# A change to a kernel

A Trainium2 kernel in Tile. Each change is traced through the code before it is run; then its result is given, and at the end why.

## The inputs

From the reference program:

~~~python
D_MODEL = 1024
BATCH = 1
SEQ = 512
DEPTH = 1
GRID_W = 64
CTX_LEN = 256
GLA_HEADS = 4
GLA_DK = 64
GLA_DV = 128
GLA_KEY = GLA_HEADS * GLA_DK
GLA_VAL = GLA_HEADS * GLA_DV
GLA_RANK = 16
GLA_CHUNK = 64
GATE_NORMALIZER = 16.0
POOL_WINDOWS = (2, 4, 8, 16)
POOL_GROUPS = 4
POOL_CH = 128
POOL_WIDTH = POOL_GROUPS * POOL_CH
N_BRANCHES = 2
N_EXPERTS = 16
D_EXPERT = 1024
EC_CAPACITY = 2
EPS = 1e-6
CTX_COLS = (GLA_KEY, GLA_VAL, GLA_RANK, GLA_RANK)
N_CTX_COLS = GLA_KEY + GLA_VAL + 2 * GLA_RANK
ALL_COLS = (N_CTX_COLS, GLA_KEY, GLA_VAL, POOL_WIDTH, N_BRANCHES * D_MODEL)
D_IN = N_CTX_COLS + GLA_KEY + GLA_VAL + POOL_WIDTH + N_BRANCHES * D_MODEL
DEPTH_2 = 2
HEAD_DIM = 64
ROPE_THETA = 10000.0
NORM_EPS = 1e-6
QUERY_BLOCK = 128
N_MEM = 256
SWA_HEADS = 8
SWA_KV_HEADS = 2
SWA_WINDOW = 128
NSA_HEADS = 8
NSA_KV_GROUPS = 2
NSA_CMP_BLOCK = 32
NSA_CMP_STRIDE = 16
NSA_SEL_BLOCK = 64
NSA_N_SEL = 16
NSA_WINDOW = 512
NSA_FORCE_BONUS = 1e4
MLA_HEADS = 8
N_BRANCH = 3
def setup_inputs(seed=0):
    out = dict(first_inputs(seed))
    for name, value in second_inputs(seed + 1).items():
        if name != "x":
            out[name + "_2"] = value
    return out
def setup_inputs(seed=0):
    import zlib
    import numpy as np
    out = dict(_drawn_inputs(seed))
    spreads = {}
    factors = {'ctx': 2.72,
     'c_ctx': 3.761,
     'norm1_g': 6.382,
     'norm2_g': 7.023,
     'b_decay': 6.935,
     'gla_norm_g': 8.0,
     'swa_sinks_2': 5.187,
     'nsa_pe_k_2': 8.0,
     'nsa_pe_v_2': 2.712,
     'mla_q_norm_2': 4.65,
     'mla_kv_norm_2': 2.802,
     'norm_xattn_2': 3.425}
    for name, (base, spread) in spreads.items():
        noise = np.random.default_rng([zlib.crc32(name.encode()), seed]).standard_normal(out[name].shape)
        drawn = base * np.exp(spread * noise) if base else spread * noise
        out[name] = jnp.asarray(drawn.astype(out[name].dtype))
    for name, factor in factors.items():
        out[name] = (out[name] * factor).astype(out[name].dtype)
    return out
~~~

## The kernel

This version passes the check below. Parts that the changes do not touch are left out, as marked.

~~~python
from contextlib import ExitStack
import concourse.bass as bass
import concourse.tile as tile
from concourse import mybir
F32 = mybir.dt.float32
F32R = mybir.dt.float32r
I32 = mybir.dt.int32
U8 = mybir.dt.uint8
AF = mybir.ActivationFunctionType
ALU = mybir.AluOpType
AX = mybir.AxisListType.X
P = 128
T = 512
NT = 4
CT = 256
D = 1024
ND = 8
EPS = 1e-6
NEG = -1e30
class Kern:
    def __init__(self, tc, a, out):
        self.tc, self.nc, self.a, self.out = tc, tc.nc, a, out
    NG, NF, NP = 10, 3, 8
    def bank(self, tag, bufs):
        return self.psum.tile([P, 512], F32, tag=tag, name=tag, bufs=bufs)
    def hi_lo(self, src, hi, lo, scale=None):
        nc = self.nc
        if scale is None:
            nc.scalar.copy(hi, src)
            nc.vector.tensor_tensor(lo, src, hi.bitcast(F32), op=ALU.subtract)
        else:
            nc.scalar.activation(hi, src, AF.Copy, scale=scale)
            nc.vector.scalar_tensor_tensor(lo, src, scale, hi.bitcast(F32), op0=ALU.mult, op1=ALU.subtract)
# ... lines 34 to 39 left out
    def piece(self, src, q, t=None):
        if t is None:
            t = self.ring.tile([P, 2, D], F32, tag="pc", name="pc", bufs=self.NP)
        self.nc.sync.dma_start(t, src[q * 256:(q + 1) * 256, :].rearrange("(k p) c -> p k c", p=P))
        return t
# ... lines 45 to 54 left out
    def mm3(self, ps, w, x, ks, start=True, stop=True):
# ... lines 56 to 61 left out
    def proj_T(self, ps, w, c, M, x, n0, N, nk, start=True, stop=True, k0=0):
# ... lines 63 to 68 left out
    def proj_tok(self, ps, w, c, C, x, n0, nk, start=True, stop=True, k0=0):
# ... lines 70 to 96 left out
        ps = self.bank(self.pst, 2)
# ... lines 98 to 104 left out
        ps = self.bank(self.pst, 2)
# ... lines 106 to 111 left out
        nc, sp = self.nc, self.sp
# ... lines 113 to 143 left out
        ps = self.bank(*(("pv", 1) if name in ("cols0", "cols1") else (self.pst, 2)))
# ... lines 145 to 147 left out
    def run(self):
        tc, nc, a = self.tc, self.nc, self.a
        with tc.tile_pool(name="cst", bufs=1, reuse_waits="tile") as self.cst, tc.tile_pool(name="dr0", bufs=1, space=bass.MemoryType.DRAM) as self.dram0, ExitStack() as self.late:
# ... lines 151 to 153 left out
            self.fill, self.side, self.kvd = [], [], [self.dram0.tile([8, P, 512], F32, name=f"kv{l}") for l in range(2)]
            self.xT = cst.tile([P, ND, T], F32, name="xT")
            self.ident = self.const("k_ident")
            self.ones = cst.tile([P, P], F32, name="ones")
# ... lines 158 to 163 left out
        src = self.a[name]
# ... lines 165 to 167 left out
    def block1(self):
        tc, nc, a = self.tc, self.nc, self.a
        with tc.tile_pool(name="wp", bufs=1, reuse_waits="tile") as self.wp, tc.tile_pool(name="b1", bufs=1, reuse_waits="tile") as self.sp, tc.tile_pool(name="dr1", bufs=1, space=bass.MemoryType.DRAM) as self.dram:
            self.wps = [self.wp]
            with tc.tile_pool(name="psA", bufs=1, space=bass.MemoryType.PSUM, reuse_waits="tile") as self.psum:
# ... lines 173 to 178 left out
        with tc.tile_pool(name="ring", bufs=1, reuse_waits="tile") as self.ring, tc.tile_pool(name="moe", bufs=1, reuse_waits="tile") as self.sp:
            self.moe()
    def ada_start(self):
        nc, sp = self.nc, self.sp
# ... lines 183 to 189 left out
        self.hi_lo(cc, ch[:, 0], ch[:, 1])
        self.ch = ch.rearrange("p z i k -> p (z i) k")
        self.ada01 = self.cst.tile([P, 2, 16], F32, name="ada01")
    def ada_first(self, n):
        nc, sp = self.nc, self.sp
        w = self.a["ada_w"][0]
        ps = self.bank("s", 2)
        for q in range(4):
# ... lines 198 to 203 left out
            if q % 2:
                w2 = self.wtiles(2, 512)
                self.hi_lo(raw, *w2)
            for i in range(2):
                k = 2 * q + i
                for z, t in enumerate(w2):
# ... lines 210 to 213 left out
        nc.scalar.copy(row, ps[:4, :])
        ps = self.bank("s", 2)
# ... lines 216 to 219 left out
        c = slice(4 * n, 4 * n + 4)
# ... lines 221 to 227 left out
    def ada_part(self, n, sp):
# ... lines 229 to 242 left out
        ps = self.bank("t", 2)
        for m in range(4):
            nc.tensor.matmul(ps[:, m:m + 1], acc[:, m * P:(m + 1) * P], self.ones[:, 0:1], start=True, stop=True)
        c = slice(4 * n, 4 * n + 4)
# ... lines 247 to 253 left out
    def modulated(self, xr, N, i, hi, lo, ks):
        nc = self.nc
        a, sh = self.ada01[:, i, 8:16], self.ada01[:, i, 0:8]
        for k in ks:
            u = self.tmp("u")[:, :N]
            nc.vector.tensor_scalar(u, xr[:, k], a[:, k:k + 1], sh[:, k:k + 1], op0=ALU.mult, op1=ALU.add)
            self.hi_lo(u, hi[:, k], lo[:, k])
    def mixer1(self):
        tc, nc, a, sp = self.tc, self.nc, self.a, self.sp
        hx = tuple(sp.tile([P, ND, T], F32R, name=f"hx{i}") for i in range(2))
        og = tuple(sp.tile([P, 4, T], F32R, tag=f"og{i}", name="og", bufs=1) for i in range(2))
        W = a["w_in"][0]
# ... lines 266 to 268 left out
        with tc.tile_pool(name="gla0", bufs=1, reuse_waits="tile") as gp:
# ... lines 270 to 278 left out
            with tc.tile_pool(name="b1c", bufs=1, side="right", reuse_waits="tile") as cp:
# ... lines 280 to 293 left out
                w = self.wload(W, 0, ND, 768, 32)
                for z, o, N in both:
                    ps = self.bank("mm", 3)
# ... lines 297 to 300 left out
                for b in range(2):
                    w = self.wload(W, 0, ND, b * P, P)
                    self.ada_part(1 + b, cp)
                    for z, o, N in both:
                        ps = self.bank("mm", 3)
                        self.proj_T(ps[:, :N], w, 0, P, z, 0, N, ND)
                        for s in range(2):
                            src = ps[s * 64:s * 64 + 64, :N]
                            nc.scalar.copy(kd[2 * b + s][0:64, o:o + N], src)
                            nc.vector.tensor_copy(kd[2 * b + s][64:128, o:o + N], src)
                for c in range(2):
                    w = [self.wload(W, q * 512, 4, 256 + c * 256, 256) for q in range(2)]
                    for t in range(6):
                        z, n0 = (hx, t * P) if t < 4 else (hc, (t - 4) * P)
                        ps = self.bank("mm", 3)
                        for q in range(2):
                            self.proj_tok(ps[:, :256], w[q], 0, 256, z, n0, 4, start=q == 0, stop=q == 1, k0=4 * q)
                        (nc.scalar.copy if t % 2 else nc.vector.tensor_copy)(vt[:, t, c * 256:c * 256 + 256], ps[:, :256])
                    self.ada_part(3 + c, cp)
            with tc.tile_pool(name="gla", bufs=1, reuse_waits="tile") as gp:
                self.gla(gp, hx, kd, vt, la, og)
                for g in range(4):
                    w = self.wload(W, 0, ND, 1568 + g * P, P)
                    ps = self.bank("mm", 3)
                    self.proj_T(ps, w, 0, P, hx, 0, T, ND)
                    u = self.gate_tile()
                    nc.scalar.copy(u, ps)
# ... lines 328 to 331 left out
        self.cstb = self.late.enter_context(tc.tile_pool(name="cstb", bufs=1, side="right", reuse_waits="tile"))
        with tc.tile_pool(name="pm", bufs=1, side="right", reuse_waits="tile") as mo:
            pm = tuple(mo.tile([P, 4, T], F32R, name=f"pm{i}") for i in range(2))
            with tc.tile_pool(name="mo", bufs=1, side="right", reuse_waits="tile") as mo:
                y0 = mo.tile([P, ND, T], F32, name="ya")
                self.fill = [lambda f=f: self.after(f) for f in gates[self.NG:]] + [lambda c=c: self.merge(0, c, og, hx, y0) for c in range(ND)]
                with tc.tile_pool(name="plp", bufs=1, reuse_waits="tile") as pp:
# ... lines 339 to 341 left out
                self.pump(len(self.fill))
                xs = [sp.tile([P, 2, D], F32, tag=f"og{i}", name="xs", bufs=1) for i in range(2)]
# ... lines 344 to 348 left out
                for c in range(ND):
                    self.merge(1, c, pm, hx, y0)
        self.hhs, self.pres, self.mr = ExitStack(), ExitStack(), ExitStack()
        right = lambda stack, name: stack.enter_context(tc.tile_pool(name=name, bufs=1, side="right", reuse_waits="tile"))
# ... lines 353 to 359 stand in the diff
    def gate_tile(self):
        return self.sp.tile([P, T], F32, tag="gate", name="gate", bufs=3)
    def after(self, f):
        with self.tc.issue_after(self.mark):
            f()
    def out_gate(self, hx, j, c):
        nc = self.nc
        w = self.wload(self.a["w_in"][0], 0, ND, 2080 + j * D + c * P, P)
        ps = self.bank("mm", 3)
        self.proj_T(ps, w, 0, P, hx, 0, T, ND)
        g = self.gate_tile()
        nc.scalar.activation(g, ps, AF.Tanh, scale=0.5)
        nc.sync.dma_start(self.gd[j][c], g)
    def merge(self, j, c, src, y, y0):
# ... lines 374 to 377 left out
        ps = self.bank("mm", 3)
# ... lines 379 to 383 left out
        nc.vector.scalar_tensor_tensor(t, g, 1.0, ps, op0=ALU.add, op1=ALU.mult)
        nc.gpsimd.tensor_tensor(t, t, y0[:, c], op=ALU.add)
        self.hi_lo(t, y[0][:, c], y[1][:, c], scale=0.5)
    def mixer1_out(self, y, xs, ep, freq, mem):
        nc, a = self.nc, self.a
        E, mp = 16, self.mrp
# ... lines 390 to 392 left out
        ps = self.bank("t", 2)
# ... lines 394 to 398 left out
        nc.scalar.activation(st[:, 0], self.ones[:, 0:NT], AF.Exp)
        psr = self.bank("pv", 1)
        acc = self.sp.tile([P, 512], F32, tag="acc", name="acc", bufs=1)
        def rows(j):
# ... lines 403 to 406 left out
            nc.scalar.copy(t, pt)
            return t
        ahead = rows(0)
        for j in range(ND):
            w = self.wload(a["w_out"][0], 0, ND, j * P, P)
            ps = self.bank("mm", 3)
# ... lines 413 to 420 left out
                nc.tensor.transpose(ps[:, t * P:(t + 1) * P], self.xT[:, j, t * P:(t + 1) * P], self.ident)
            c = slice(j * P, (j + 1) * P)
            self.hi_lo(ps.rearrange("p (t c) -> p t c", c=P), *(h[:, :, c] for h in self.hh))
            if j < 4:
# ... lines 425 to 432 stand in the diff
        ps = self.bank("t", 2)
        for t in range(NT):
            nc.tensor.transpose(ps[:, t * E:(t + 1) * E], lg[:, t * P:(t + 1) * P], self.ident[:E, :E])
        s3 = ps[:, :NT * E].rearrange("p (t e) -> p t e", e=E)
# ... lines 437 to 441 left out
        nc.vector.tensor_tensor(aff, aff, st[:, 0].unsqueeze(2).to_broadcast(B), op=ALU.subtract)
# ... lines 443 to 446 left out
        ps = self.bank("t", 2)
# ... lines 448 to 452 left out
        self.hi_lo(rt, self.rr[:, 0], self.rr[:, 1])
    def decays(self, cp, la, rT, upb):
        nc = self.nc
        es = []
        for t in range(6):
            ps = self.bank("mm", 3)
            nc.tensor.matmul(ps, rT[:, t * P:(t + 1) * P], upb, start=True, stop=True)
            if t % 2 == 0:
                two = cp.tile([P, D], F32, tag="tm4", name="tm", bufs=4)
# ... lines 462 to 464 left out
            es.append(e)
            if t % 2:
                nc.scalar.activation(two, two, AF.Exp, scale=-1.0)
        for t, e in enumerate(es):
            nc.scalar.activation(e, e, AF.Ln, bias=1.0)
            nc.gpsimd.tensor_tensor(la[:, t], la[:, t], e, op=ALU.subtract)
    def gla(self, gp, hx, kd, vt, la, og):
        nc, a, sp = self.nc, self.a, self.sp
        W = a["w_in"][0]
# ... lines 474 to 481 left out
        for h in range(4):
            b, s = divmod(h, 2)
            if s == 0:
                w = self.wload(W, 0, ND, 800 + b * P, P)
                psq = self.bank("mm", 3)
                self.proj_T(psq, w, 0, P, hx, 0, T, ND)
                qs = []
                for s2 in range(2):
# ... lines 490 to 493 left out
                    qs.append(qd)
            qd = qs[s]
            hc = slice(h * P, h * P + P)
# ... lines 497 to 499 left out
            for o, n in ((0, NT), (T, 2)):
# ... lines 501 to 509 left out
                nc.scalar.copy(B, ps[:, :N])
# ... lines 511 to 513 left out
                for d, last in ((0, 63), (1, 0)):
                    r = slice(64 * d, 64 * d + 64)
                    nc.vector.tensor_copy(dec[r, c0:c0 + 2 * n], E3[r, :, last])
                if o == 0:
                    nc.vector.tensor_tensor(q1, qd, E, op=ALU.mult)
                    for d, mid in ((0, 31), (1, 32)):
                        r = slice(64 * d, 64 * d + 64)
                        nc.vector.tensor_tensor(M3[r], B3[r], B3[r, :, mid:mid + 1].to_broadcast([64, 2 * n, 64]), op=ALU.subtract)
# ... lines 522 to 529 left out
                for d, last in ((0, 63), (1, 0)):
                    r = slice(64 * d, 64 * d + 64)
                    nc.vector.tensor_tensor(M3[r], B3[r, :, last:last + 1].to_broadcast([64, 2 * n, 64]), B3[r], op=ALU.subtract)
# ... lines 533 to 536 left out
            for g, n in ((0, 4), (4, 2)):
# ... lines 538 to 540 left out
                (nc.scalar.copy if g else nc.vector.tensor_copy)(
# ... lines 542 to 544 left out
            for t0, n in ((0, 4), (4, 2)):
                for s in range(2):
                    r = slice(64 * s, 64 * s + 64)
# ... lines 548 to 550 left out
                    (nc.scalar.copy if s else nc.vector.tensor_copy)(
# ... lines 552 to 554 left out
            def step(dst, src, n, r):
                nc.vector.scalar_tensor_tensor(dst[r], src[r], dec[r, n:n + 1], kv[r, n], op0=ALU.mult, op1=ALU.add)
            seq = []
            for d in range(2):
                r = slice(64 * d, 64 * d + 64)
# ... lines 560 to 563 left out
                for n in cn[1:-1]:
                    one.append((Sc, src, n, r))
                    src = Sc
                one.append((S[:, xn[0]], src, cn[-1], r))
                for n, m in zip(xn[:-1], xn[1:]):
                    one.append((S[:, m], S[:, n], n, r))
                seq.append(one)
# ... lines 571 to 574 left out
            for d in range(2):
                ps = self.bank("s", 2)
                r = slice(64 * d, 64 * d + 64)
                for t in range(NT):
                    tt = slice(t * P, (t + 1) * P)
                    self.mark = nc.tensor.matmul(ps[:, tt], k3[r, tt], q2[r, tt], start=True, stop=True).ins
# ... lines 581 to 587 left out
            w = self.wload(W, 0, ND, 1056 + h * P, P)
            psg = self.bank("mm", 3)
# ... lines 590 to 594 left out
            for t in range(NT):
                tt = slice(t * P, (t + 1) * P)
# ... lines 597 to 608 left out
            self.hi_lo(o, og[0][:, h], og[1][:, h], scale=0.5)
    def pool_branch(self, pp, pm):
# ... lines 611 to 613 left out
        def means(g):
# ... lines 615 to 628 left out
            self.hi_lo(pt, *ut)
# ... lines 630 to 635 left out
            nc.vector.tensor_tensor(m, m, u, op=ALU.subtract)
            mh = st[g] = [pp.tile([P, T], F32R, tag=f"mh{i}", name="mh", bufs=2) for i in range(2)]
            self.hi_lo(m, *mh)
        def groups(g):
            mh = st.pop(g)
            wg = self.wload(a["pool_w"][0, g], 0, 1, 0, P)
            ps = self.bank("mm", 3)
            self.mm3(ps, tuple((lambda k, t=t: t[:, 0, :]) for t in wg), ((lambda k: mh[0]), (lambda k: mh[1])), [(0, 0)])
            self.hi_lo(ps, pm[0][:, g], pm[1][:, g], scale=self.c1["pool_scale"][:, g:g + 1])
# ... lines 645 to 650 left out
    def moe(self):
        tc, nc, a, sp = self.tc, self.nc, self.a, self.sp
        E, CAP = 16, 64
# ... lines 654 to 663 left out
                slot[:, t, 4 * g:4 * g + 4].unsqueeze(2).to_broadcast([P, 4, CAP]), op=ALU.is_equal)
        wgt = sp.tile([CAP, E], F32, name="wgt")
        affs = sp.tile([P, NT, 48], F32R, name="affs")
        nc.gpsimd.memset(affs.bitcast(F32), 0.0)
# ... lines 668 to 675 stand in the diff
                nc.vector.max(out=m8, in_=aT)
                nc.vector.match_replace(out=aT, in_to_replace=m8, in_values=aT, imm_value=-1.0)
            nc.vector.tensor_scalar(aT, aT, 0.0, None, op0=ALU.is_lt)
            ps = self.bank("t", 2)
            for t in range(NT):
                nc.tensor.transpose(ps[:, t * E:(t + 1) * E], aT[:, t * P:(t + 1) * P], self.ident[:E, :E])
            mk = mp.tile([P, NT, E], F32, name="mk")
            nc.vector.tensor_copy(mk, ps[:, :NT * E].rearrange("p (t e) -> p t e", e=E))
# ... lines 684 to 690 stand in the diff
            for t in range(1, NT):
                nc.vector.tensor_tensor(slot[:, t:NT], slot[:, t:NT], tot[:, t - 1:t].to_broadcast([P, NT - t, E]), op=ALU.add)
# ... lines 693 to 699 stand in the diff
            fill = []
            lp = ohT = None
            def pump(n=1):
                for f in fill[:n]:
                    f()
                del fill[:n]
            def gather(g):
                t4 = mp.tile([P, 4, ND, CAP], F32, tag="xg", name="xg", bufs=2)
                gc = slice(g * 256, (g + 1) * 256)
                banks = (("x", 1), ("y", 2), ("u", 2)) if g == 0 else (("x", 1),)
                r = mp.tile([P, 256], F32, tag="rg", name="rg", bufs=1)
                ps = [None]
                for j in range(4):
                    xg[4 * g + j] = t4[:, j]
                def factors():
                    p = self.bank(*banks[-1])
                    for z in range(2):
                        for t in range(NT):
                            nc.tensor.matmul(p[:, :256], self.rr[:, z, t:t + 1].to_broadcast([P, P]), oh[:, t, gc],
                                             start=z + t == 0, stop=z == 1 and t == NT - 1)
                    nc.scalar.copy(r, p[:, :256])
                def chunk(k):
                    if k % 2 == 0 or g == 0:
                        ps[0] = self.bank(*banks[k % len(banks)])
                    o = ps[0][:, (k % 2) * 256:(k % 2) * 256 + 256]
                    for i in range(2):
                        for t in range(NT):
                            nc.tensor.matmul(o, hh[i][:, t, k * P:(k + 1) * P], oh[:, t, gc],
                                             start=i + t == 0, stop=i == 1 and t == NT - 1)
                    u = mp.tile([P, 256], F32, tag="xu", name="xu", bufs=2)
                    nc.vector.scalar_tensor_tensor(u, o, self.a2[:, k:k + 1], r, op0=ALU.mult, op1=ALU.mult)
                    nc.scalar.activation(t4[:, :, k, :], u.rearrange("p (e s) -> p e s", s=CAP), AF.Identity, bias=self.sh2[:, k:k + 1])
                return [factors] + [lambda k=k: chunk(k) for k in range(ND)]
            def slots():
                def turn(p):
                    ps = self.bank("sc", 1)
                    for t in range(NT):
                        nc.tensor.transpose(ps[:, t * P:(t + 1) * P], oh[:, t, p * P:(p + 1) * P].bitcast(F32), self.ident)
                    (nc.scalar.copy if p % 2 else nc.vector.tensor_copy)(ohT[:, p], ps)
                def weights(i):
                    ps = self.bank("sc", 1)
                    for t in range(NT):
                        nc.tensor.matmul(ps[:48, :], affs[:, t, :], oh[:, t, i * 512:(i + 1) * 512], start=t == 0, stop=t == NT - 1)
                    lo = mp.tile([E, 512], F32, tag="half", name="half", bufs=2)
                    nc.scalar.copy(lo, ps[32:48, :])
                    al = mp.tile([E, 512], F32, tag="gs", name="gs", bufs=2)
                    nc.vector.tensor_tensor(al, ps[0:E, :], lo, op=ALU.add)
                    pt = self.bank("sc", 1)
                    for e in range(8):
# ... lines 749 to 755 stand in the diff
                    for k in range(2):
                        c = 2 * q + k
                        for side in range(2):
# ... lines 759 to 764 stand in the diff
            def whole(ps, tag):
                b = mp.tile([CAP, 512], F32, tag="half", name="half", bufs=2)
                nc.scalar.copy(b, ps[64:128, :])
                s = mp.tile([CAP, 512], F32, tag=tag, name=tag, bufs=2)
                nc.vector.tensor_tensor(s, ps[0:64, :], b, op=ALU.add)
# ... lines 770 to 782 stand in the diff
                    nc.vector.tensor_tensor(u, u, g, op=ALU.mult)
                    acts[e].append(u)
            def turn(e):
                psT = self.bank("x", 1)
                for h, g in enumerate(acts.pop(e)):
# ... lines 788 to 793 left out
            def half(src, x, h):
                ps = self.bank("y", 2)
                for q in range(2):
                    t = self.ring.tile([P, 2, D], F32, tag="pc", name="pc", bufs=self.NP).rearrange("p a c -> p (a c)")
                    t = t.rearrange("p (k c) -> p k c", c=512)
                    nc.sync.dma_start(t, src[q * 512:(q + 1) * 512, h * 512:(h + 1) * 512].rearrange("(k p) c -> p k c", p=P))
                    for k in range(4):
                        c = 4 * q + k
                        s = 64 * (c % 2)
# ... lines 803 to 811 stand in the diff
                r = slice(64 * s, 64 * s + 64)
                for h in range(2):
                    y = whole(yps[h] if yps else half(W, x, h), "yo")
                    c = slice(h * 512, h * 512 + 512)
                    nc.vector.tensor_scalar(y, y, wgt[:, e:e + 1], None, op0=ALU.mult)
                    nc.scalar.copy(ys[p][0][r, c], y)
                    nc.vector.tensor_tensor(ys[p][1][r, c], y, ys[p][0][r, c].bitcast(F32), op=ALU.subtract)
            def scatter(ps_):
                def chunk(k):
                    ps = self.bank(*(("x", 1), ("g", 2), ("sc", 1), ("u", 2))[k % 4]) if ps_[0] == 7 else self.bank("sc", 1)
                    n = 0
                    for p in ps_:
                        for i in range(2):
                            nc.tensor.matmul(ps, ys[p][i][:, k * P:(k + 1) * P], ohT[:, p, :], start=n == 0, stop=n == 2 * len(ps_) - 1)
# ... lines 826 to 842 stand in the diff
                    down(e - 1)
                    if e in (4, 8, 12):
                        fill += scatter([e // 2 - 2, e // 2 - 1])
                    elif e in (14, 16):
                        fill += scatter([e // 2 - 1])
                if e < E:
                    turn(e)
            pump(len(fill))
        self.pres.close()
        self.hhs.close()
    def unit(self, name, dt=F32R):
        return self.sp.tile([P, 512], dt, tag="un", name=name, bufs=self.NU)
    def tmp(self, name, dt=F32):
        return self.sp.tile([P, 512], dt, tag="tm", name=name, bufs=5)
    def block2(self):
        tc, nc, a = self.tc, self.nc, self.a
        self.NU = 42
        self.pst = "pt"
        with (
            tc.tile_pool(name="wp2", bufs=1, reuse_waits="tile") as self.wp,
            tc.tile_pool(name="cst2", bufs=1, reuse_waits="tile") as self.cst,
            tc.tile_pool(name="b2", bufs=1, reuse_waits="tile") as self.sp,
            tc.tile_pool(name="dr2", bufs=1, space=bass.MemoryType.DRAM) as self.dram,
            tc.tile_pool(name="psD", bufs=1, space=bass.MemoryType.PSUM, reuse_waits="tile") as self.psum,
        ):
            self.wps = [self.wp]
            tabs = []
            for i in range(4):
                t = self.cst.tile([P, T], F32, name=f"rope{i}")
                nc.scalar.dma_start(t, self.roped[i])
                tabs.append(t)
# ... lines 874 to 877 left out
    def pump(self, n):
        for f in self.fill[:n]:
            f()
            if self.side:
                self.side.pop(0)()
        self.fill = self.fill[n:]
    def share(self, slots):
        self.pump(-(-len(self.fill) // slots))
    def constants2(self):
# ... lines 887 to 890 left out
        self.g2 = [{n: cols[:, off[l * 6 + i]:] for i, n in enumerate(names)} for l in range(2)]
# ... lines 892 to 938 left out
    def memory_rows(self):
# ... lines 940 to 946 left out
        nc.vector.tensor_scalar(s, s, 1.0 / D, EPS, op0=ALU.mult, op1=ALU.add)
# ... lines 948 to 951 left out
    def memory(self, tms, i):
        nc = self.nc
        g, g1 = (self.g2[l]["norm_mem_2"] for l in range(2))
        if i == 0:
            self.hm = self.mrp.tile([P, ND, 256], F32, name="hm")
        ps = self.bank("t", 2)
        m = [self.tmp("m", F32R) for _ in range(2)]
        for s in range(2):
            k, c = 2 * i + s, slice(256 * s, 256 * s + 256)
            for t in range(2):
                nc.tensor.transpose(ps[:, s * 256 + t * P:s * 256 + (t + 1) * P], tms[t][:, k * P:(k + 1) * P], self.ident)
            nc.vector.tensor_scalar(self.hm[:, k], ps[:, c], g[:, k:k + 1], None, op0=ALU.mult)
            self.hi_lo(ps[:, c], *(h[:, c] for h in m), scale=g1[:, k:k + 1])
# ... lines 965 to 969 left out
    def norm_add(self, n, k, x, square=True):
        g, acc, h = n
        hi, lo = self.unit("nh"), self.unit("nl")
        self.hi_lo(x, hi, lo, scale=g[:, k:k + 1])
        h[0].append(hi)
        h[1].append(lo)
# ... lines 976 to 978 left out
        return self.sp.tile([P, T], F32, tag="rstd", name="rstd", bufs=2)
    def norm_end(self, n):
        r = self.rtile()
        self.rstd(n[1], D, T, r)
        return n[2], r
    def first_norm(self):
# ... lines 985 to 990 left out
        for k in range(ND):
            q = slice(32 * (k % 4), 32 * (k % 4) + 32)
# ... lines 993 to 998 left out
            for ps, s in zip(psr, (sq, sg)):
                nc.tensor.matmul(ps[q, :], self.ones[:, 0:32], s, start=k < 4, stop=k > 3)
        rows = [self.tmp("row") for _ in range(2)]
        nc.scalar.copy(rows[0], psr[0])
        nc.vector.tensor_copy(rows[1], psr[1])
        ps = self.bank("pt", 2)
# ... lines 1005 to 1008 left out
        nc.vector.tensor_scalar(v, ps[:, :8], 1.0 / D, None, op0=ALU.mult)
# ... lines 1010 to 1020 left out
        self.fill += self.mem_kv(1, range(4), True)
        self.pump(4)
        self.side = [lambda k=k: keep(k) for k in range(ND)]
        return n[2], r, xd
    def mmT(self, ps, w, c, M, x, ks, start=True, stop=True, w0=0):
        nc = self.nc
        n = len(ks)
        for i, k in enumerate(ks):
# ... lines 1029 to 1032 left out
    def block128(self, src, c0, x, nk=ND, tag="mm"):
        w = self.wload(src, 0, nk, c0, P)
        ps = self.bank(tag, 2)
        self.mmT(ps, w, 0, P, x, range(nk))
        return ps
    def scaled(self, ps, r, name="sc"):
        t = self.tmp(name)
        self.nc.vector.tensor_tensor(t, ps, r, op=ALU.mult)
        return t
    def rope(self, ps, i, r=None):
# ... lines 1043 to 1052 left out
        (nc.vector if r is None else nc.gpsimd).tensor_tensor(t1, ps, cos, op=ALU.mult)
# ... lines 1054 to 1085 left out
        return self.sp.tile([P, n], F32, tag=name, name=name, bufs=4)
# ... lines 1087 to 1119 left out
    def causal_values(self, p, v, O, start=True, stop=True):
# ... lines 1121 to 1127 left out
        first = start
        for i, (blocks, uses) in enumerate(groups):
            f = self.flip([blk(*b) for b in blocks])
            for n, (c0, c1, j, o) in enumerate(uses):
                for z in range(2):
                    nc.tensor.matmul(O[:, o:o + c1 - c0], v[j], f[z][:, c0:c1], start=first,
                                     stop=stop and i == 2 and n == 1 and z == 1, skip_group_check=True)
                    first = False
# ... lines 1136 to 1203 left out
    def layer(self, l, h, r, xd):
        nc, a, xT, g = self.nc, self.a, self.xT, self.g2[l]
        W = a["w_in_2"][l]
        fill = self.fill
# ... lines 1208 to 1265 left out
            t = self.sp.tile([P, 512], F32, tag="gt", name="gl", bufs=3)
# ... lines 1267 to 1299 left out
                        nc.tensor.transpose(pt[:, t * P:(t + 1) * P], m["pc"][gr][:, t * P:(t + 1) * P], self.ident)
# ... lines 1301 to 1314 left out
        self.fill += [lambda: pair(1)] + b1[0:1] + [lambda: pair(2)] + b1[1:2] + [lambda: pair(3)] + b1[2:]
# ... lines 1316 to 1327 left out
        if l == 0:
            self.fill += self.mem_kv(1, range(4, 8))
        h, r = self.cross(l, h, r)
        return self.ffn(l, h, r)
    def gate(self, W, h, r, b, c):
        t = self.sp.tile([P, 512], F32, tag="gt", name="gt", bufs=3)
        self.nc.vector.tensor_tensor(t, self.block128(W, 2744 + b * D + c * P, h), r, op=ALU.mult)
        self.nc.scalar.activation(t, t, AF.Tanh, scale=0.5)
        return t
    def branch(self, l, b, c, g, o, y=None):
        nc, xT = self.nc, self.xT
        W = self.a[("w_br_a_2", "w_br_b_2", "w_br_c_2")[b]][l]
        ps = self.block128(W, c * P, o, 4)
# ... lines 1341 to 1344 left out
        nc.vector.scalar_tensor_tensor(t, g, 1.0, ps, op0=ALU.add, op1=ALU.mult)
        nc.gpsimd.tensor_tensor(xT[:, c], xT[:, c], t, op=ALU.add)
        if b == 2:
            hi, lo = self.unit("yh"), self.unit("yl")
            self.hi_lo(xT[:, c], hi, lo, scale=0.5)
            y[0].append(hi)
            y[1].append(lo)
    def misc(self, W, h, r, kpd):
        nc = self.nc
        raw = self.wp.tile([P, 1024], F32, tag="wr", name="wr", bufs=3)[:, :512].rearrange("p (k c) -> p k c", c=64)
        for c0, c1, s0 in ((0, 32, 2712), (32, 56, 2048)):
            nc.sync.dma_start(raw[:, :, c0:c1], W[:, s0:s0 + c1 - c0].rearrange("(k p) c -> p k c", p=P))
        nc.gpsimd.memset(raw[:, :, 56:64], 0.0)
        w = self.wp.tile([P, 1024], F32R, tag="wh", name="wh", bufs=2).rearrange("p (k c) -> p k c", c=P)
        self.hi_lo(raw, w[:, :, 0:64], w[:, :, 64:128])
        ps = self.bank("mm", 2)
# ... lines 1361 to 1363 left out
        t, f = self.tmp("mt"), self.tmp("mf")
        nc.scalar.copy(t[0:64], ps[64:128])
# ... lines 1366 to 1382 left out
        self.hi_lo(t1[0:32], kp[0][0:32], kp[1][0:32])
# ... lines 1384 to 1386 left out
    def compress(self, l, W, h, r):
# ... lines 1388 to 1394 left out
        for i in range(2):
            ps = self.block128(W, 1280 + i * P, h)
            x = self.sp.tile([P, 528], F32, tag="cx", name="cx", bufs=1)
            for g in range(2):
                gr = slice(64 * g, 64 * g + 64)
# ... lines 1400 to 1417 left out
            if i == 0:
                nc.tensor.matmul(po[0:64, 0:64], w2, zz, start=True, stop=True)
                for g in range(2):
                    for s in range(2):
                        self.hi_lo(po[0:64, g * 32:g * 32 + 32], *(bd[g][q][64 * s:64 * s + 64, 32 * s:32 * s + 32] for q in range(2)), scale=0.0625)
            else:
                nc.tensor.matmul(po[0:64, 0:64], zz, w2, start=True, stop=True)
                for g in range(2):
                    for hh in range(4):
                        rr = slice(32 * hh, 32 * hh + 32)
                        self.hi_lo(po[g * 32:g * 32 + 32, 0:64], vz[g][rr, hh, 0:64], vz[g][rr, hh, 64:128], scale=0.5)
        return bd, vz
    def cmp_probs(self, ps, gate, gr):
        nc = self.nc
        B = [P, NT, 4, 32]
        e = self.unit("pc", F32)
# ... lines 1434 to 1439 left out
        nc.vector.tensor_tensor(e3, e3, m.unsqueeze(2).to_broadcast([P, 16, 32]), op=ALU.subtract)
# ... lines 1441 to 1448 left out
    def mla_pe(self, l, ql, ped):
        nc, a = self.nc, self.a
        for g in range(2):
            w = self.wtiles(3, P)
            for k0, n in ((0, 2), (2, 1)):
                r4 = self.wraw(a["mla_w_q_b_2"][l], k0 * P, n, g * 384, 384).rearrange("p k (h e) -> p k h e", e=96)
                self.hi_lo(r4[:, :, :, 64:96], *(t[:, k0:k0 + n].rearrange("p k (h e) -> p k h e", e=32) for t in w))
            ps = self.bank("mm", 2)
# ... lines 1457 to 1459 left out
            self.hi_lo(q, *pe, scale=96 ** -0.5)
            for z in range(2):
                nc.sync.dma_start(ped[g, z], pe[z].bitcast(F32))
    def mla_pair(self, l, pp, ql, kl, ped, kpd, out):
# ... lines 1464 to 1472 left out
        self.hi_lo(r4[:, :, :, 0:64], *(t.rearrange("p k (h e) -> p k h e", e=64) for t in w))
        ps = self.bank("mm", 2)
        self.mmT(ps, w, 0, P, ql, range(3))
        for s in range(2):
            self.hi_lo(ps[64 * s:64 * s + 64], tiles[s][0][0:64], tiles[s][1][0:64], scale=96 ** -0.5)
# ... lines 1478 to 1480 left out
        self.hi_lo(r4[:, :, :, 0:64], *(t.rearrange("p k (h e) -> p k h e", e=64) for t in wk))
        self.hi_lo(r4[:, :, :, 64:128], *(t.rearrange("p k (h e) -> p k h e", e=64) for t in wv))
        ps = self.bank("mm", 2)
        self.mmT(ps, wk, 0, P, kl, range(2))
        for s in range(2):
            self.hi_lo(ps[64 * s:64 * s + 64], tiles[s][2][0:64], tiles[s][3][0:64])
        ps = self.bank("mm", 2)
        for t in range(NT):
            tt = slice(t * P, (t + 1) * P)
# ... lines 1490 to 1492 left out
                nc.tensor.matmul(ps[:, tt], kl[1][k][:, tt], wv[0][:, k, :], start=False, stop=k == 1)
        p4 = ps.rearrange("p (t h d) -> p t h d", h=2, d=64)
        for s in range(2):
            v = self.unit("mv").rearrange("p (t d) -> p t d", d=P)
# ... lines 1497 to 1522 stand in the diff
        hm = ([], [])
        d = self.kvd[l]
        def start():
            for i in range(4):
                for z in range(2):
                    m = self.unit("mh")
                    nc.sync.dma_start(m.bitcast(F32), self.memd[:, z, i])
                    hm[z].extend(m[:, 256 * s:256 * s + 256] for s in range(2))
        def part(i):
            raw = self.wraw(W, 0, ND, i * P, P)
            w = self.wtiles(ND, P)
            nc.scalar.copy(w[0], raw)
            (nc.gpsimd if pool else nc.vector).tensor_tensor(w[1], raw, w[0].bitcast(F32), op=ALU.subtract)
            ps = self.bank("mm", 2)
            self.mmT(ps[:, :256], w, 0, P, hm, range(ND))
            t = self.sp.tile([P, 512], F32R, tag="gt", name="xkv", bufs=3)
            if i < 4:
                self.hi_lo(ps[:, :256], t[:, 0:256], t[:, 256:512])
            else:
                f = self.tmp("xv")
                nc.scalar.copy(f[:, :256], ps[:, :256])
# ... lines 1544 to 1546 left out
                self.hi_lo(pt[:, :256], t[:, 0:256], t[:, 256:512])
            nc.sync.dma_start(d[i], t.bitcast(F32))
        return [start] + [lambda i=i: part(i) for i in parts]
    def cross(self, l, h, r):
# ... lines 1551 to 1554 left out
        for i in range(8):
            t = self.unit("xkv")
            nc.sync.dma_start(t.bitcast(F32), self.kvd[l][i])
            kv.append(t.rearrange("p (n c) -> p n c", n=2))
        out = ([], [])
        def query(hd, tag="mm"):
            q = self.unit("xq"), self.unit("xql")
            self.hi_lo(self.scaled(self.block128(a["w_xq_2"][l], hd * P, h, tag=tag), r), *q, scale=sc)
            return q
        def probs(hd, q):
# ... lines 1565 to 1567 left out
            for u in range(2):
                s = self.bank("s", 2)
                c = slice(2 * u, 2 * u + 2)
                for i in range(2):
                    t = 2 * u + i
                    o, tt = s[:, i * 256:(i + 1) * 256], slice(t * P, (t + 1) * P)
# ... lines 1574 to 1584 left out
        def values(hd, p):
            vt = kv[4 + hd]
            O = self.bank("o", 2)
            for j in range(2):
                f = self.flip([p[t][:, j * P:(j + 1) * P] for t in range(NT)])
                c = slice(j * P, (j + 1) * P)
# ... lines 1591 to 1594 left out
            self.hi_lo(O, hi, lo)
            out[0].append(hi)
            out[1].append(lo)
# ... lines 1598 to 1608 left out
        for j in range(ND):
            ps = self.block128(a["w_xo_2"][l], j * P, out, 4, tag="s" if j % 4 > 1 else "mm")
# ... lines 1611 to 1613 left out
    def ffn(self, l, h, r):
        nc, a, xT = self.nc, self.a, self.xT
        F = 2816
        W, Wd = a["w_gate_up_2"][l], a["w_down_2"][l]
# ... lines 1618 to 1620 left out
        for f0, nf in ((0, 13), (13, 9)):
            act = ([], [])
            for f in range(f0, f0 + nf):
                pg = self.block128(W, f * P, h)
                pu = self.block128(W, F + f * P, h, tag="s")
# ... lines 1626 to 1631 left out
                self.hi_lo(t, hi, lo, scale=0.5)
                act[0].append(hi)
                act[1].append(lo)
# ... lines 1635 to 1651 left out
    def finish(self, j):
        nc, sp, x = self.nc, self.sp, self.xT
# ... lines 1654 to 1656 left out
        if j % 4 == 0:
            self.fps = [self.bank("mm" if t < 2 else "s", 2) for t in range(NT)]
        g = self.tmp("xg")
        nc.scalar.activation(g, x[:, j], AF.Copy, scale=self.cf[:, j:j + 1])
        self.sq_acc(self.facc, x[:, j], j == 0, T)
        c = slice((j % 4) * P, (j % 4 + 1) * P)
        for t in range(NT):
            nc.tensor.transpose(self.fps[t][:, c], g[:, t * P:(t + 1) * P], self.ident)
        if j == 3:
            for t in range(NT):
                (nc.scalar.copy if t % 2 else nc.vector.tensor_copy)(self.ot[t][0], self.fps[t])
        if j == ND - 1:
            y = self.inv_rms(self.facc, D, NT)
# ... lines 1670 to 1677 left out
def constants():
# ... lines 1679 to 1686 left out
    for w in (2, 4, 8, 16):
        n = [np.minimum(np.arange(s) + w // 2, s) - np.maximum(np.arange(s) - w // 2, 0) for s in (8, 64)]
        cnt.append((n[0][:, None] * n[1][None, :]).reshape(-1))
    icnt = (1.0 / np.stack(cnt)).astype(f)
    prow, pcol = np.zeros((P, 4, NT, 8), f), np.zeros((P, 4, 64), f)
    for g, w in enumerate((2, 4, 8, 16)):
# ... lines 1693 to 1702 left out
    for n, dim in enumerate((64, 32)):
        half = dim // 2
        for p in range(P):
            d = p % dim
            if d < half:
                rot[p + half, n, p] = -1
            else:
                rot[p - half, n, p] = 1
        freq[:, n] = (10000.0 ** (-np.arange(half, dtype=np.float64) / half)).astype(f)[i % half]
# ... lines 1712 to 1743 left out
~~~

## The check

Each version is built for the chip and then run in the instruction-level simulator with its race detector on. The run must end, and the outputs must be finite and agree with the reference within bounds. A version can fail by a data race, a semaphore race, a deadlock, NaN or inf, wrong values, a read of memory that it has not written, or a refusal by the build. The simulator fills memory that was never written with NaN and refuses most reads of bytes that still belong to an earlier tile. Tile gives a tile its slot at its first write; tiles of one tag take their slots in the order in which the code first writes them, while other ready work may be reordered; a deadlock over slots is found when the kernel is built.

## Change 1, to the kernel above

~~~diff
--- before.py
+++ after.py
@@ -353,7 +353,7 @@
         hp = right(self.hhs, "hh")
         self.hh = [hp.tile([P, NT, D], F32R, name=f"hh{i}") for i in range(2)]
         pre = right(self.pres, "pre")
-        self.pre = [pre.tile([P, 2, D], F32, name=f"pre{i}") for i in range(4)]
+        self.pre = lambda: [pre.tile([P, 2, D], F32, tag=f"pre{i}", name=f"pre{i}", bufs=1) for i in range(4)]
         self.mrp = right(self.mr, "mr")
         with tc.tile_pool(name="early", bufs=1, side="right", reuse_waits="tile") as ep:
             self.mixer1_out(hx, xs, ep, freq, mem)
@@ -425,8 +425,9 @@
                 self.memory(mem, j)
             elif j < 6:
                 self.rope_tables(ep, freq, j - 4)
-        for i, t in enumerate(self.pre):
-            self.piece(a["w_gate_e"][0, 0], i, t)
+        self.wm = [t.rearrange("p a c -> p (a c)").rearrange("p (k c) -> p k c", c=256) for t in self.pre()]
+        for i, t in enumerate(self.wm):
+            nc.sync.dma_start(t, a["w_xkv_2"][0][:, i * 256:i * 256 + 256].rearrange("(k p) c -> p k c", p=P))
         rt = self.inv_rms(acc, D, NT)
         lg = mp.tile([E, T], F32, name="lg")
         nc.vector.tensor_copy(lg, psr[:E, :])
@@ -668,8 +669,17 @@
         self.hi_lo(self.aff, affs[:, :, 0:E], affs[:, :, 32:48])
         with tc.tile_pool(name="moe0", bufs=1, reuse_waits="tile") as mp, tc.tile_pool(name="psB", bufs=1, space=bass.MemoryType.PSUM, reuse_waits="tile") as self.psum:
             self.sp = sp = mp
-            self.NU = 1
             sut = self.const("k_sut", pool=mp)
+            first = [[self.piece(a[n][0, 0], q) for q in range(4)] for n in ("w_gate_e", "w_up_e")]
+            for i in range(4):
+                half, store = self.mem_kv0(i)
+                half(0)
+                if i < 3:
+                    half(1)
+                    store()
+            first.append(self.pre())
+            for q, t in enumerate(first[2][:3]):
+                self.piece(a["w_down_e"][0, 0], q, t)
             aT = self.aT
             for i in range(CAP // 8):
                 m8 = mp.tile([E, 8], F32, tag="m8", name="m8", bufs=2)
@@ -684,7 +694,7 @@
             ps = self.bank("t", 2)
             mf = mk.rearrange("p t e -> p (t e)")
             nc.tensor.matmul(ps[:, 0:64], sut, mf, start=True, stop=True)
-            nc.tensor.matmul(ps[:, 64:128], self.ones, mf, start=True, stop=True)
+            sums = nc.tensor.matmul(ps[:, 64:128], self.ones, mf, start=True, stop=True)
             tot = mp.tile([P, NT, E], F32, name="tot")
             nc.vector.tensor_copy(tot, ps[:, 64:128].rearrange("p (t e) -> p t e", e=E))
             nc.vector.tensor_scalar(slot, ps[:, 0:64].rearrange("p (t e) -> p t e", e=E), 1.0, None, op0=ALU.add)
@@ -693,7 +703,10 @@
             nc.vector.tensor_tensor(slot, slot, mk, op=ALU.mult)
             for t in range(NT):
                 one_hot(0, t)
-            self.mem_kv0()
+            with tc.issue_after(sums.ins):
+                half(1)
+            store()
+            self.piece(a["w_down_e"][0, 0], 3, first[2][3])
         self.mr.close()
         with tc.tile_pool(name="moe1", bufs=1, reuse_waits="tile") as mp, tc.tile_pool(name="psC", bufs=1, space=bass.MemoryType.PSUM, reuse_waits="tile") as self.psum:
             xg = {}
@@ -749,7 +762,7 @@
                         nc.tensor.transpose(pt[:CAP, e * E:(e + 1) * E], al[:, e * CAP:(e + 1) * CAP], self.ident[:E, :E])
                     nc.vector.tensor_copy(wgt[:, 8 * i:8 * i + 8], pt[:CAP, 8 * i:8 * i + 7 * (E + 1) + 1:E + 1])
                 return [lambda i=i: weights(i) for i in range(2)] + [lambda p=p: (turn(p), turn(p + 1)) for p in range(0, E // 2, 2)]
-            def product(src, x, tag, pre=None):
+            def product(src, x, tag, pre=None, between=()):
                 pss = [self.bank(tag, 2) for _ in range(2)]
                 for q in range(4):
                     w = pre[q] if pre else self.piece(src, q)
@@ -759,6 +772,8 @@
                             h = (c + side) % 2
                             nc.tensor.matmul(pss[h][64 * side:64 * side + 64, :], x[:, c, :], w[:, k, h * 512:(h + 1) * 512],
                                              start=c < 2, stop=c > 5)
+                    for f in between[2 * q:2 * q + 2]:
+                        f()
                     if q % 2:
                         pump()
                 return pss
@@ -770,13 +785,13 @@
                 return s
             acts, aTs, ys = {}, {}, {}
             def up(e):
-                gps = product(a["w_gate_e"][0, e], xg[e], "g", None if e else self.pre)
+                gps = product(a["w_gate_e"][0, e], xg[e], "g", None if e else first[0], () if e else rest)
                 gs = [whole(ps, "gs") for ps in gps]
                 for g in gs:
                     th = mp.tile([CAP, 512], F32, tag="half", name="th", bufs=2)
                     nc.scalar.activation(th, g, AF.Tanh, scale=0.5)
                     nc.vector.scalar_tensor_tensor(g, th, 1.0, g, op0=ALU.add, op1=ALU.mult)
-                ups = product(a["w_up_e"][0, e], xg[e], "u")
+                ups = product(a["w_up_e"][0, e], xg[e], "u", None if e else first[1])
                 acts[e] = []
                 for g, ps in zip(gs, ups):
                     u = whole(ps, "us")
@@ -803,9 +818,17 @@
                         nc.tensor.matmul(ps[s:s + 64, :], x[:, c, :], t[:, k, :], start=c < 2, stop=c > 5)
                 pump()
                 return ps
+            def late():
+                nonlocal lp, ohT
+                self.pres.close()
+                lp = self.pres.enter_context(tc.tile_pool(name="late", bufs=1, side="right", reuse_waits="tile"))
+                ohT = lp.tile([P, E // 2, T], F32R, name="ohT")
+                fill.extend(slots()[2:])
             def down(e):
                 W, x = a["w_down_e"][0, e], aTs.pop(e)
-                yps = product(W, x, "y") if e < E - 1 else None
+                yps = product(W, x, "y", None if e else first[2]) if e < E - 1 else None
+                if e == 0:
+                    late()
                 p, s = divmod(e, 2)
                 if s == 0:
                     ys[p] = tuple(lp.tile([P, D], F32R, tag=f"y{i}", name=f"y{i}", bufs=2) for i in range(2))
@@ -826,17 +849,15 @@
                             n += 1
                     nc.vector.scalar_tensor_tensor(xT[:, k], ps, self.gt2[:, k:k + 1], xT[:, k], op0=ALU.mult, op1=ALU.add)
                 return [lambda k=k: chunk(k) for k in range(ND)]
-            for f in gather(0):
+            rest = gather(0)
+            for f in rest[:5]:
                 f()
+            rest = rest[5:]
             fill += [lambda g=g: [one_hot(g, t) for t in range(NT)] for g in range(1, 4)]
+            fill += slots()[:2]
             for e in range(E + 1):
                 if e < E:
                     up(e)
-                    if e == 0:
-                        self.pres.close()
-                        lp = self.pres.enter_context(tc.tile_pool(name="late", bufs=1, side="right", reuse_waits="tile"))
-                        ohT = lp.tile([P, E // 2, T], F32R, name="ohT")
-                        fill += slots()
                     if e % 4 == 0 and e + 4 < E:
                         fill += gather(e // 4 + 1)
                 if e:
@@ -1497,26 +1518,27 @@
             self.hi_lo(p4[:, :, s], v[:, :, 0:64], v[:, :, 64:128])
             t = tiles[s]
             out[2 * pp + s] = (t[0], t[1]), (t[2], t[3]), [v[:, i] for i in range(NT)]
-    def mem_kv0(self):
-        nc, W = self.nc, self.a["w_xkv_2"][0]
-        for i in range(0, 8, 2):
-            w = self.ring.tile([P, 2, D], F32, tag="pc", name="pc", bufs=self.NP).rearrange("p a c -> p (a c)")
-            w = w.rearrange("p (k c) -> p k c", c=256)
-            nc.sync.dma_start(w, W[:, i * P:i * P + 256].rearrange("(k p) c -> p k c", p=P))
-            ps = self.bank("mm", 2)
+    def mem_kv0(self, i):
+        nc, w = self.nc, self.wm[i]
+        ps = self.bank("mm", 4)
+        def half(s):
+            c = slice(s * P, s * P + P)
+            for k in range(ND):
+                lhs, rhs = (w[:, k, c], self.hm[:, k]) if i < 2 else (self.hm[:, k, c], w[:, k])
+                nc.tensor.matmul(ps[:, s * 256:s * 256 + 256], lhs, rhs, start=k == 0, stop=k == ND - 1)
+        def store():
+            f = self.mrp.tile([P, 512], F32, tag="kf", name="kf", bufs=1)
+            nc.scalar.copy(f, ps)
             for s in range(2):
-                c = slice(s * P, s * P + P)
-                for k in range(ND):
-                    lhs, rhs = (w[:, k, c], self.hm[:, k]) if i < 4 else (self.hm[:, k, c], w[:, k])
-                    nc.tensor.matmul(ps[:, s * 256:s * 256 + 256], lhs, rhs, start=k == 0, stop=k == ND - 1)
-            for s in range(2):
-                t = self.sp.tile([P, 512], F32R, tag="gt", name="xkv", bufs=4)
-                src, dst = ps[:, s * 256:s * 256 + 256], [t[:, z * 256:z * 256 + 256] for z in range(2)]
-                if i >= 4:
-                    src = ps.rearrange("p (q h d) -> p q h d", q=2, d=P)[:, :, s]
+                t = self.mrp.tile([P, 512], F32R, tag="gt", name="xkv", bufs=2)
+                src, dst = f[:, s * 256:s * 256 + 256], [t[:, z * 256:z * 256 + 256] for z in range(2)]
+                if i >= 2:
+                    src = f.rearrange("p (q h d) -> p q h d", q=2, d=P)[:, :, s]
                     dst = [z.rearrange("p (q d) -> p q d", d=P) for z in dst]
-                self.hi_lo(src, *dst)
-                nc.gpsimd.dma_start(self.kvd[0][i + s], t.bitcast(F32))
+                nc.scalar.copy(dst[0], src)
+                nc.gpsimd.tensor_tensor(dst[1], src, dst[0].bitcast(F32), op=ALU.subtract)
+                nc.gpsimd.dma_start(self.kvd[0][2 * i + s], t.bitcast(F32))
+        return half, store
     def mem_kv(self, l, parts, pool=False):
         nc, a = self.nc, self.a
         W = a["w_xkv_2"][l]
~~~

### Trace

1. Hunks in order.
- `self.pre` becomes a lambda giving tiles of tags `pre0..3`, `bufs=1`, 8 KiB each.
- `mixer1_out` loads `w_xkv_2[0]` into them as `self.wm`, no longer `w_gate_e` pieces.
- In moe0: eight ring pieces in `first`, split `mem_kv0(i)` on PSUM tag `mm` with 4 bufs, second `self.pre()` for `w_down_e[0,0]`.
- `sums` is named; the last `half(1)`, `store()` and `pre3` piece come later.
- `product` gains `between`; `up(0)` uses `first[0]`, `first[1]`, and `down(0)` uses `first[2]`.
- `late()` moves the closing of `pres` into `down(0)`.
- Gather 0 is split 5 + 4; `slots()[:2]` enters `fill` early.
- `mem_kv0` stages through `kf` and `gt` in `mrp`.

2. `wm` shapes. A `[P,2,1024]` tile flattens to 2048 columns, which is 8 × 256. The source `[1024, 256]` as `(k p) c -> p k c` is `[128, 8, 256]`, so they match. The old code took columns `i * P` with i = 0, 2, 4, 6; the new takes `i * 256` with i = 0..3, the same columns. `i < 4` becomes `i < 2`, and `kvd[0][i + s]` becomes `kvd[0][2 * i + s]`. Every index corresponds.

3. Does the second `self.pre()` overwrite weights still in use? Each tag has one slot. `first[2][q]` for q = 0..2 is first written by `self.piece(a["w_down_e"][0, 0], q, t)`, after both halves of `mem_kv0(q)` in the code. Index 3 is written only after the late `half(1)`. Its slot is freed when the accessors of `wm[3]` have finished, all traced earlier, so no circle forms. The new pieces go on the sync queue, and none of the matmuls they wait for needs a later sync DMA.

4. Ring: tag `pc` has `NP` = 8 slots, and `first[0]` and `first[1]` take exactly 8. The next `pc` writes are in `up(1)`, after `up(0)` has read all eight. `down(0)` takes none from the ring, since `first[2]` is given. The old use of `pc` inside `mem_kv0` is gone, so eight suffice.

5. PSUM in `mem_kv0`. One bank holds halves at columns 0:256 and 256:512. In `half(1)`, `start` clears the bank's written bits, but the Trainium skill's PSUM page says the data stay, and half 0 has already stopped. For i = 3 other matmuls run between, in other banks (`t`). `mm` 4 + `t` 2 = 6 of 8; no other tag shows in the printed moe0 lines. `issue_after(sums.ins)` has the form used with `self.mark`; it only puts PE work behind an earlier matmul, on which nothing of `half(1)` has a reverse dependency.

6. `store`. ScalarE copies PSUM to `f`, then GpSimd reads `f` and `dst[0]`, both in SBUF. That respects the rule that GpSimd has no PSUM access. For i ≥ 2, `f` splits as q=2, h=2, d=128, matching `dst` of `[P,2,128]`. An F32R output from `nc.gpsimd.tensor_tensor` also occurs in `mem_kv` with `pool`. `kf` with one buffer and `gt` with two simply wait in order; the DMA reads `t` before its slot turns over. `mr.close()` comes after the last `store()`.

7. Space. `mrp` gains 2 + 2×2 = 6 KiB per partition, while moe0 loses 4×2 = 8 KiB. `mrp` is open together with `early`, whose other tiles are left out, so the total there cannot be formed.

8. Names. The loop binds `half` in `moe`, and later `def half(src, x, h)` rebinds it. The one-argument calls all precede the def; `down` runs afterwards and finds the three-argument one. `lp` and `ohT` are set to None in `moe` and declared `nonlocal` in `late`, so `down` and `turn` see the new tiles.

9. Does `up(0)` read parts of `xg[0]` not yet written? `rest[:5]` is `factors` and chunks 0..3. The gate product at q=0 reads c = 0, 1 and then `between[0:2]` emits chunks 4, 5. q=1 reads c = 2, 3 and then chunks 6, 7 follow. q=2 reads c = 4, 5 and q=3 reads 6, 7. Each write precedes its read. These chunks use banks `y`, `u`, `x`, `y`, apart from the open `g` pair.

10. `fill` by count. Before `up(0)`: one-hots 1..3, `weights(0)`, `weights(1)`. `up(0)` pumps four, so `weights(0)` comes at q=3 of the up product. Gather 1 adds 9. `up(1)` pumps `weights(1)`, `factors`, chunks 0, 1; `down(0)`'s product pumps chunks 2, 3; then `late()` appends four turn pairs. At e=2 six more go: chunks 4..7 and two pairs; at e=3 the remaining pairs. `xg[4..7]` is full before `up(4)`. `wgt[:, 0:8]` is written before `down(0)` reads column 0, and columns 8..15 are written in `up(1)`. Turns precede `scatter([0, 1])` at e=4. No `turn` runs while `ohT` is None.

11. Is `weights(0)` inside the up product a slot trap? Its `al` takes tag `gs`, `bufs=2`, while both `gs` tiles of `up(0)` are live until `nc.vector.tensor_tensor(u, u, g, op=ALU.mult)`, which is later in the code. Strictly in code order, VectorE would stall on `al` before the multiply that frees its slot. Tile may move other ready work ahead, however, so the question is whether the multiply depends on `al`. `weights(0)` is pumped after the q=3 matmuls, so `ups` does not wait behind its transposes.

12. The other shared tag there is `half`, two slots. `lo` holds one until `al` is written. The first `b` of `whole(ps, "us")` takes the other and is freed by its add; the second `b` reuses it. So both multiplies can run, `gs[0]` is freed, and `al` is written. The order within `gs` is gs0, gs1, `al`, then `up(1)`'s; within `half` it is `lo`, b, b. `sc` is held by `weights(0)` alone. No circle among slots exists; the case relies on the reordering that Tile does.

13. `late()`. `pres` closes after the matmuls reading `first[2]` are traced. `mr` is already closed, so `pres` is the top of the right-hand stack over `hhs`. `late` holds `ohT` 16 KiB and y tiles 2×2×4 = 16 KiB, 32 KiB in all: the size of the four `pre` tiles. Its first writes follow the old reads through the tile dependencies.

14. Weighing. No wrong index, early read or unordered access came out. The riskiest new access is `al` in `gs` during `up(0)`; the free second `half` slot, which lets both `u` multiplies proceed, closes it. The remaining doubts are the 6 KiB in `mrp` beside `early` and the scheduler's handling of `al`. The version is expected to pass, with a deadlock over slots the next likeliest result.

Verdict before the run: it passes the check (chance of passing: 75 in 100).

### Result

The version passed the check.

## Why change 1 passed

A near version read memory that it had not written, or went out of bounds:

~~~text
RuntimeError: Attempt to read data for sbuf tensor wgt_4116 (id: 606) accessed memory that's potentially conflicting with
  - xs_3234 (line 343, 
~~~

From that version to this one:

~~~diff
--- before.py
+++ after.py
@@ -824,5 +824,5 @@
                 lp = self.pres.enter_context(tc.tile_pool(name="late", bufs=1, side="right", reuse_waits="tile"))
                 ohT = lp.tile([P, E // 2, T], F32R, name="ohT")
-                fill.extend(slots())
+                fill.extend(slots()[2:])
             def down(e):
                 W, x = a["w_down_e"][0, e], aTs.pop(e)
@@ -855,4 +855,5 @@
             rest = rest[5:]
             fill += [lambda g=g: [one_hot(g, t) for t in range(NT)] for g in range(1, 4)]
+            fill += slots()[:2]
             for e in range(E + 1):
                 if e < E:
~~~

The easiest place to break is the order in which `wgt` is written and read. `weights(0)` writes `wgt[:, 0:8]`, and `down(0)` reads `wgt[:, e:e + 1]` right after its product and `late()`. With `yps` given, nothing pumps between.

`fill += slots()[:2]` keeps this right. It queues `weights(0)` fourth, behind three one-hot entries. Each `product` pumps twice, so `up(0)` pumps four and `weights(0)` runs at q=3 of its second product. The one-hots for group 1, which it needs, are already traced.

The near version queued all six `slots()` entries in `late()`, inside `down(0)`. By code order, `up(0)` used up the three one-hots, `up(1)` pumped four of gather 1's nine entries and `down(0)` two more. So `weights(0)` stood behind three chunks when column 0 of `wgt` was read. The message fits: it refuses a read of `wgt_4116` over bytes still counted to `xs_3234`, an earlier tile.

The rule comes from the checker: for most reads, bytes must be written by the new tile before they are read. The turn pairs, `slots()[2:]`, stay in `late()`, because they write `ohT`, which is made there.

The trace in hindsight. The forecast was right. Step 10 decided it: its count puts `weights(0)` at the fourth pump of `up(0)`, before `down(0)` reads `wgt`, and the near version's run confirms that this is the order that matters. Step 14 ranked `al` in `gs` as the riskiest access; the near run shows that the `wgt` order was the closer edge, which step 10 had closed. The result settles steps 11 and 12: the build found no deadlock over `gs` and `half`. It also settles the space doubt of step 7, whose total rested on left-out lines. No chip run is shown.

To carry over. When queued work that writes a tile is moved or split, count the pumps up to the first read of that tile and check that the writing entry has been popped by then, while entries needing a later tile stay behind its creation.
